# A change to a kernel

A Trainium2 kernel in raw Bass. Each change is traced through the code before it is run; then its result is given, and at the end why.

## The inputs

From the reference program:

~~~python
D_MODEL = 1024
BATCH = 1
SEQ = 1024
DEPTH = 1
D_LRU = 1024
LRU_HEADS = 16
LRU_BW = D_LRU // LRU_HEADS
RG_C = 8.0
CONV_K = 4
D_SSD = 1024
SSD_HEAD_DIM = 64
SSD_HEADS = D_SSD // SSD_HEAD_DIM
SSD_GROUPS = 4
SSD_STATE = 128
SSD_CHUNK = 128
SSD_CONV_DIM = D_SSD + 2 * SSD_GROUPS * SSD_STATE
D_MIX = D_LRU + D_SSD
IN_COLS = 2 * D_LRU + D_SSD + SSD_CONV_DIM + SSD_HEADS
MOE_GROUPS = 4
EXPERTS_PER_GROUP = 8
N_EXPERTS = MOE_GROUPS * EXPERTS_PER_GROUP
TOP_K = 2
D_EXPERT = 512
MOE_BLOCK = 128
EPS = 1e-6
kernel_name = "hybrid_rglru_ssd_hmoe_trunk"
~~~

The reference program's inputs, by name, type and shape:

~~~text
x: float32 [1, 1024, 1024]
norm_mix: float32 [1, 1024]
w_in: float32 [1, 1024, 5136]
lru_conv_w: float32 [1, 4, 1024]
lru_conv_b: float32 [1, 1024]
lru_wa: float32 [1, 16, 64, 64]
lru_ba: float32 [1, 16, 64]
lru_wx: float32 [1, 16, 64, 64]
lru_bx: float32 [1, 16, 64]
lru_lambda: float32 [1, 1024]
lru_norm: float32 [1, 1024]
ssd_conv_w: float32 [1, 4, 2048]
ssd_conv_b: float32 [1, 2048]
ssd_dt_bias: float32 [1, 16]
ssd_a_log: float32 [1, 16]
ssd_d: float32 [1, 16]
ssd_norm: float32 [1, 1024]
w_out: float32 [1, 2048, 1024]
norm_ffn: float32 [1, 1024]
w_coarse: float32 [1, 1024, 4]
b_coarse: float32 [1, 4]
w_fine: float32 [1, 4, 1024, 8]
b_fine: float32 [1, 4, 8]
w_gate: float32 [1, 32, 1024, 512]
w_up: float32 [1, 32, 1024, 512]
w_down: float32 [1, 32, 512, 1024]
final_norm: float32 [1024]
~~~

## The kernel

This version passes the check below. Parts that the changes do not touch are left out, as marked.

~~~python
from contextlib import ExitStack
import numpy as np
import concourse.bass as bass
from concourse import mybir
F32 = mybir.dt.float32
I32 = mybir.dt.int32
ALU = mybir.AluOpType
ACT = mybir.ActivationFunctionType
AX_X = mybir.AxisListType.X
P = 128
D = 1024
SEQ = 1024
KT = D // P
TT = SEQ // P
NH = 16
HD = 64
NG = 4
CONV_K = 4
MG, EG = 4, 8
NE = MG * EG
DE = 512
EPS = 1e-6
DT_COL = 5 * D
N_IN = DT_COL // P
T_GATE, T_Z, T_XBC = 8, 16, 24
NR = MG + NE
MAX_OVER = 15
NBLK = NE + MAX_OVER + 1
CH = KT + DE // P
PV_SIZES = dict(norm_mix=8, lru_cw=32, lru_cb=8, lru_ba=8, lru_bx=8, lam=8, lru_norm=8,
                ssd_norm=8, ssd_cw=64, ssd_cb=16, ssd_d=8)
PV = {}
for _n, _s in PV_SIZES.items():
    PV[_n] = sum(PV_SIZES[m] for m in list(PV_SIZES)[:list(PV_SIZES).index(_n)])
NPV = sum(PV_SIZES.values())
class Steps:
    def __init__(self, eng, sem):
        self.eng, self.sem, self.done, self.turn = eng, sem, 0, None
    def link(self, ins):
        ins.then_inc(self.sem, 1)
        self.done += 1
        self.eng.wait_ge(self.sem, self.done if self.turn is None else self.turn + self.done)
    def begin(self, i, per):
        self.turn, self.first, self.per = i * per, self.done, per
    def end(self, trips):
        assert self.done - self.first == self.per, (self.done - self.first, self.per)
        self.turn, self.done = None, self.first + trips * self.per
def link(eng, ins, sem, value):
    ins.then_inc(sem, 1)
    eng.wait_ge(sem, value)
def build(nc, a):
    with ExitStack() as ctx:
        def sb(name, shape, dt=F32):
            return ctx.enter_context(nc.sbuf_tensor(name, shape, dt))
        def sem(name):
            return ctx.enter_context(nc.semaphore(name))
        def dram(name, shape):
            return nc.dram_tensor(name, shape, F32).ap()
        acs_d, ea_d = dram("acs_d", [NH, SEQ]), dram("ea_d", [NH, SEQ])
        h2_d, y_d = dram("h2_d", [SEQ, D]), dram("y_d", [2 * SEQ, D])
        ps = ctx.enter_context(nc.psum_tensor("ps", [P, 8, 512], F32))
        def pair(b):
            return ps[:, b:b + 2, :].rearrange("p b n -> p (b n)")
        hT = sb("hT", [P, KT, SEQ])
        XBC = sb("XBC", [P, 16, SEQ])
        HR = sb("HR", [P, KT, SEQ])
        pv = sb("pv", [P, NPV])
        ident = sb("ident", [P, P])
        ones = sb("ones", [P, P])
        prep = sb("prep", [P, 4, 8])
        eps = sb("eps", [P, 2])
        stat = sb("stat", [P, 8, 16])
        scratch = sb("scratch", [P, 18944])
        def area(at, *dims):
            n = int(np.prod(dims))
            assert at + n <= 18944, (at, dims)
            t = scratch[:, at:at + n]
            if len(dims) == 2:
                return t.rearrange("p (a b) -> p a b", b=dims[1])
            if len(dims) == 3:
                return t.rearrange("p (a b c) -> p a b c", b=dims[1], c=dims[2])
            return t
        win = area(0, 3, KT * P)
        xall = area(3072, KT, D)
# ... lines 85 to 88 left out
        DT, ACS, WD, EA = (area(9216 + 1024 * k, D)[0:NH, :] for k in range(4))
# ... lines 90 to 95 left out
        U, XE, XO = area(3072, D), area(4096, D), area(5120, D)
        TR, TI, AA, TG = (area(k, D) for k in (6144, 7168, 8192, 14720))
        A2 = area(15744, D)
        Q = area(16768, D)
        wblk = area(17792, 2, P)
        XC = area(3072, 12, P)
        L = [area(4608, NH, P), area(6656, NH, P)]
        EAB = area(8704, KT, P)
        XDT, XW = area(9728, D), area(10752, D)
        BT, SM = area(11776, NG, P), area(12288, NG, P)
        STATE, YT = area(12800, D), area(13824, D)
        G, SQ = area(14848, D), area(15872, D)
        ACCL = area(17000, D)
# ... lines 109 to 111 left out
        Z = [area(3072, D), area(4096, D)]
        ACCS = area(5120, D)
        WO_L, WO_S = XBC[:, 8:16, :], hT[:, :, :]
        X2 = area(6144, TT, D)
        XR = [area(0, D), area(1024, D)]
        H2 = [area(2048, D), area(3072, D)]
        H2T = area(4096, KT, P)
        wr = area(14336, KT, NR)
        LG = area(14624, TT, NR)
        nrow = area(14912, 2 * D + NR)
        cst = sb("cst", [P, 128 + 16 + 8 + 8 + 128])
        tab_f = sb("tab_f", [P, 2, NBLK])
        tab_i = sb("tab_i", [P, 2, NBLK], I32)
        iota, rowid1 = cst[:, 0:P], cst[:, P:P + 16]
        tokid, falling = cst[:, P + 16:P + 24], cst[:, P + 24:P + 32]
        above = cst[:, P + 32:2 * P + 32]
        over = sb("over", [P, 16])
        over_i = sb("over_i", [P, 16], I32)
        wts = sb("wts", [P, 2, TT])
        const_in, late_in = sem("const_in"), sem("late_in")
        x_in = [sem(f"x_in{t}") for t in range(TT)]
        act_step, dve_step, pool_step = sem("act_step"), sem("dve_step"), sem("pool_step")
        par_done = sem("par_done")
        dev_ready, inv_ready, xn_ready, xt_ready, ht_done = map(
            sem, ("dev_ready", "inv_ready", "xn_ready", "xt_ready", "ht_done"))
        dt_mm, dt_v, sp_arg, sp_exp, dt_ready, scr_out, dec_ready = map(
            sem, ("dt_mm", "dt_v", "sp_arg", "sp_exp", "dt_ready", "scr_out", "dec_ready"))
        w_in_sem = [sem(f"w_in{s}") for s in range(3)]
        wblk_in = sem("wblk_in")
        wc_in = [sem("wc_in0"), sem("wc_in1")]
        lru_mm, xe_mm, xo_mm, gt_mm = map(sem, ("lru_mm", "xe_mm", "xo_mm", "gt_mm"))
        tap_u, tap_e, tap_o, u_ready, cv_e, cv_o = map(
            sem, ("tap_u", "tap_e", "tap_o", "u_ready", "cv_e", "cv_o"))
# ... lines 145 to 151 left out
        xw_ready, sm_ready, diff_ready, min_ready, e_ready, m_ready, st_upd, comb = map(
            sem, ("xw_ready", "sm_ready", "diff_ready", "min_ready", "e_ready", "m_ready",
                  "st_upd", "comb"))
        bt_ready, g_act, lru_g, sql, accl, xd_ready, lru_w = map(
            sem, ("bt_ready", "g_act", "lru_g", "sql", "accl", "xd_ready", "lru_w"))
        z_in = [sem("z_in0"), sem("z_in1")]
# ... lines 158 to 161 left out
        ss_mm, devo, invo = sem("ss_mm"), sem("devo"), sem("invo")
        wol_mm, wos_mm, x2_l, x2_s = map(sem, ("wol_mm", "wos_mm", "x2_l", "x2_s"))
        dev2, inv2, h2_ready = sem("dev2"), sem("inv2"), sem("h2_ready")
        h2_out = [sem("h2_out0"), sem("h2_out1")]
        ht2_mm, ht2_act, lg_mm, lg_done = map(sem, ("ht2_mm", "ht2_act", "lg_mm", "lg_done"))
        rt = XBC[:, 8:16, :].rearrange("p a n -> p (a n)")
        at = [0]
        def route_tile(*dims):
            n = int(np.prod(dims))
            t = rt[:, at[0]:at[0] + n]
            at[0] += n
            if len(dims) == 2:
                return t.rearrange("p (a b) -> p a b", b=dims[1])
            if len(dims) == 3:
                return t.rearrange("p (a b c) -> p a b c", b=dims[1], c=dims[2])
            return t
        r_eq, r_pos, r_oh = (route_tile(TT, MG) for _ in range(3))
        r_fo = route_tile(TT, MG, EG)
# ... lines 180 to 187 left out
        r_A = route_tile(2 * TT, P)
        r_B = route_tile(2 * TT, 2, NBLK)
        r_ge = route_tile(16, NE)
        rt_arg, rt_exp, rk_in, rk_mm, ab_in, tab_mm, tab_ready = map(
            sem, ("rt_arg", "rt_exp", "rk_in", "rk_mm", "ab_in", "tab_mm", "tab_ready"))
        ring = [HR[:, j, :] if j < KT else XBC[:, j - KT, :] for j in range(CH)]
        XB, XT, YB = hT[:, 0, :], hT[:, 1, :], hT[:, 4, :]
        SG, HID, HIDT = hT[:, 2, 0:DE], hT[:, 2, DE:2 * DE], hT[:, 3, 0:DE]
        pad = sb("pad", [P, 2])
        idx_g, idx_s = sb("idx_g", [P, 1], I32), sb("idx_s", [P, 1], I32)
        wch_in = [sem(f"wch_in{j}") for j in range(CH)]
        ch_used, xb_in, xb_mm, xt_act, sg_act, hid_ready, hidt_mm, hidt_done, yb_act, y_out = map(
            sem, ("ch_used", "xb_in", "xb_mm", "xt_act", "sg_act", "hid_ready", "hidt_mm",
                  "hidt_done", "yb_act", "y_out"))
        YL = [XBC[:, 8 + 2 * p:10 + 2 * p, :] for p in range(2)]
        O = [XBC[:, 12 + p, :] for p in range(2)]
        yl_in = [sem("yl_in0"), sem("yl_in1")]
        x3_ready = [sem("x3_ready0"), sem("x3_ready1")]
        dev3, o_ready = sem("dev3"), sem("o_ready")
        out_done = [sem("out_done0"), sem("out_done1")]
        block = ctx.enter_context(nc.Block())
        def param(name, i, k=0):
            return pv[:, bass.ds(i + (PV[name] + k), 1)]
        @block.sync
        def _(sp):
            for t in range(TT):
                sp.dma_start(xall[:, t, :], a["x"][t]).then_inc(x_in[t], 16)
                if t == 1:
# ... lines 216 to 218 left out
                    sp.dma_start(hpar, a["hpar"]).then_inc(const_in, 16)
            def w_tile(slot, tile, signal):
                sp.dma_start(win[:, slot, :], a["win"][bass.ds(tile, 1)].rearrange(
                    "a p n -> p (a n)")).then_inc(signal, 16)
            with sp.Fori(0, 8) as i:
# ... lines 224 to 231 left out
                w_tile(2, i * 2 + (T_XBC + 1), w_in_sem[2])
            sp.dma_start(cst[:, :], a["cst"]).then_inc(late_in, 16)
            sp.wait_ge(lru_done, 8)
            sp.dma_start(tri, a["tri"]).then_inc(late_in, 16)
# ... lines 236 to 240 left out
            with sp.Fori(0, 4) as i:
                for p in range(2):
# ... lines 243 to 245 left out
                    sp.wait_ge(ts_mm, c)
                    sp.dma_start(XC, XBC[:, 0:12, bass.ds(c * P, P)]).then_inc(xc_in, 16)
                    sp.wait_ge(y_mm[p], i)
                    sp.dma_start(L[p], acs_d[:, bass.ds(c * P, P)].partition_broadcast(P)
# ... lines 250 to 267 left out
            sp.wait_ge(accs, 8)
            sp.dma_start(wr, a["wr"]).then_inc(late_in, 16)
            sp.dma_start(nrow, a["nrow"].partition_broadcast(P)).then_inc(late_in, 16)
            for t in range(TT):
                if t >= 2:
                    sp.wait_ge(x2_l, t - 1)
                sp.dma_start(XR[t % 2], a["x"][t]).then_inc(xr_in[t % 2], 16)
                if t >= 1:
                    sp.wait_ge(h2_ready, t)
                    sp.dma_start(h2_d[P * (t - 1):P * t, :], H2[(t - 1) % 2]).then_inc(
                        h2_out[(t - 1) % 2], 16)
            sp.wait_ge(h2_ready, TT)
            sp.dma_start(h2_d[P * (TT - 1):, :], H2[(TT - 1) % 2]).then_inc(
                h2_out[(TT - 1) % 2], 16)
            sp.wait_ge(wol_mm, TT)
            sp.wait_ge(wos_mm, TT)
            def chunk(j, e):
                sp.dma_start(ring[j], a["moe"][bass.ds(e * CH + j, 1)].rearrange(
                    "a p n -> p (a n)")).then_inc(wch_in[j], 16)
            for j in range(CH):
                sp.dma_start(ring[j], a["moe"][j]).then_inc(wch_in[j], 16)
            with sp.Fori(1, NE) as e:
                for j in range(CH):
                    sp.wait_ge(ch_used, e * CH + (j + 1 - CH))
                    chunk(j, e)
            sp.wait_ge(tab_ready, 1)
            n_over = sp.value_load(over_i[0:1, 15:16], min_val=0, max_val=MAX_OVER)
            with sp.Fori(0, MAX_OVER) as o:
                with sp.If(n_over > o):
                    e = sp.value_load(over_i[0:1, bass.ds(o, 1)], min_val=0, max_val=NE - 1)
                    for j in range(CH):
                        sp.wait_ge(ch_used, o * CH + ((NE - 1) * CH + j + 1))
                        chunk(j, e)
            with sp.Fori(0, TT // 2) as i:
                for p in range(2):
                    sp.wait_ge(y_out, n_over * 16 + NE * 16)
                    sp.wait_ge(x3_ready[p], i)
                    sp.dma_start(YL[p], y_d.rearrange("(t p k) d -> t p k d", p=P, k=2)[
                        bass.ds(i * 2 + p, 1)].rearrange("a p k d -> p (a k) d")
                        ).then_inc(yl_in[p], 16)
# ... lines 308 to 310 left out
        def _(pe):
            def project(slot, bank, signal):
                for h in range(2):
                    mm = project_half(slot, bank, h)
                mm.then_inc(signal, 1)
            def project_half(slot, bank, h):
                for k in range(KT):
                    mm = pe.matmul(ps[:, bank + h, :], win[:, slot, k * P:(k + 1) * P],
                                   hT[:, k, h * 512:(h + 1) * 512], start=(k == 0),
                                   stop=(k == KT - 1))
                return mm
# ... lines 322 to 363 left out
            pe.matmul(ps[:, 1, 0:TT * NH], ones[0:NH, :], dd.rearrange("h c k -> h (c k)"),
                      start=True, stop=True).then_inc(prep_mm, 1)
            pe.wait_ge(prep_done, 2)
            pe.wait_ge(cv_o, 8)
# ... lines 368 to 429 left out
            pe.wait_ge(late_in, 64)
            def out_half(t, bank, y, w, signal):
                for h in range(2):
                    for k in range(KT):
                        mm = pe.matmul(ps[:, bank + h, :], y[:, k, t * P:(t + 1) * P],
                                       w[:, k, h * 512:(h + 1) * 512], start=(k == 0),
                                       stop=(k == KT - 1))
                mm.then_inc(signal, 1)
            def turn_h2(t):
                pe.wait_ge(h2_ready, t + 1)
                if t >= 1:
                    pe.wait_ge(ht2_act, t)
                for k in range(KT):
                    mm = pe.transpose(ps[:, 4 + k // 4, (k % 4) * P:(k % 4 + 1) * P],
                                      H2[t % 2][:, k * P:(k + 1) * P], ident[:, :])
                mm.then_inc(ht2_mm, 1)
            def route(t):
                pe.wait_ge(ht2_act, t + 1)
                if t >= 1:
                    pe.wait_ge(lg_done, t)
                for k in range(KT):
                    mm = pe.matmul(ps[:, 6, 0:NR], H2T[:, k, :], wr[:, k, :],
                                   start=(k == 0), stop=(k == KT - 1))
                mm.then_inc(lg_mm, 1)
# ... lines 454 to 474 left out
            pe.matmul(ps[:, 7, TT * NE:TT * NE + NE], ones[:, :], r_tot, start=True,
                      stop=True).then_inc(rk_mm, 1)
            pe.wait_ge(ab_in, 1)
            for n in range(2 * TT):
                mm = pe.matmul(ps[:, 7, 0:2 * NBLK], r_A[:, n, :],
                               r_B[:, n, :, :].rearrange("p a b -> p (a b)"),
                               start=(n == 0), stop=(n == 2 * TT - 1))
            mm.then_inc(tab_mm, 1)
            def turn_rows(count):
                pe.wait_ge(xb_in, count * 16)
                for k in range(KT):
                    mm = pe.transpose(ps[:, 2 + k // 4, (k % 4) * P:(k % 4 + 1) * P],
                                      XB[:, k * P:(k + 1) * P], ident[:, :])
                mm.then_inc(xb_mm, 1)
            def block_products(b):
                pe.wait_ge(xt_act, b + 1)
                pe.wait_ge(hid_ready, b)
                for k in range(KT):
                    pe.wait_ge(wch_in[k], b * 16 + 16)
                    for h in range(2):
                        mm = pe.matmul(ps[:, h, :], XT[:, k * P:(k + 1) * P],
                                       ring[k][:, h * DE:(h + 1) * DE], start=(k == 0),
                                       stop=(k == KT - 1))
                    mm.then_inc(ch_used, 1)
                turn_rows(b + 2)
                pe.wait_ge(hid_ready, b + 1)
                for k in range(DE // P):
                    mm = pe.transpose(ps[:, 4, k * P:(k + 1) * P], HID[:, k * P:(k + 1) * P],
                                      ident[:, :])
                mm.then_inc(hidt_mm, 1)
                pe.wait_ge(hidt_done, b + 1)
                pe.wait_ge(yb_act, b)
                for k in range(DE // P):
                    pe.wait_ge(wch_in[KT + k], b * 16 + 16)
                    for h in range(2):
                        mm = pe.matmul(ps[:, 5 + h, :], HIDT[:, k * P:(k + 1) * P],
                                       ring[KT + k][:, h * 512:(h + 1) * 512],
                                       start=(k == 0), stop=(k == DE // P - 1))
                    mm.then_inc(ch_used, 1)
            turn_rows(1)
            with pe.Fori(0, NE) as b:
                block_products(b)
            n_over = pe.value_load(over_i[0:1, 15:16], min_val=0, max_val=MAX_OVER)
            with pe.Fori(0, MAX_OVER) as o:
                with pe.If(n_over > o):
                    block_products(o + NE)
        @block.scalar
        def _(act):
            st = Steps(act, act_step)
# ... lines 524 to 621 left out
            for t in range(TT):
                act.wait_ge(x2_s, t + 1)
                if t >= 1:
                    act.wait_ge(h2_ready, t)
                st.link(act.activation(ACCS, X2[:, t, :], ACT.Square,
                                       accum_out=stat[:, 0, t:t + 1]))
                link(act, act.activation(stat[:, 1, t:t + 1], stat[:, 0, t:t + 1], ACT.Sqrt,
                                         bias=eps[:, 0:1], scale=1.0 / D), dev2, t + 1)
                act.wait_ge(ht2_mm, t + 1)
                if t >= 1:
                    act.wait_ge(lg_mm, t)
                link(act, act.activation(H2T.rearrange("p k n -> p (k n)"), pair(4), ACT.Copy),
                     ht2_act, t + 1)
            act.wait_ge(rt_arg, 1)
            link(act, act.activation(r_exp, r_exp, ACT.Exp), rt_exp, 1)
            def block_functions(b):
                act.wait_ge(ch_used, b * CH + KT)
                act.wait_ge(hid_ready, b)
                link(act, act.activation(SG, ps[:, 0, :], ACT.Silu), sg_act, b + 1)
                act.wait_ge(xb_mm, b + 2)
                link(act, act.activation(XT, pair(2), ACT.Copy), xt_act, b + 2)
                act.wait_ge(ch_used, b * CH + CH)
                act.wait_ge(y_out, b * 16)
                act.activation(YB, pair(5), ACT.Copy).then_inc(yb_act, 1)
            act.wait_ge(xb_mm, 1)
            link(act, act.activation(XT, pair(2), ACT.Copy), xt_act, 1)
            with act.Fori(0, NE) as b:
                block_functions(b)
            n_over = act.value_load(over_i[0:1, 15:16], min_val=0, max_val=MAX_OVER)
            with act.Fori(0, MAX_OVER) as o:
                with act.If(n_over > o):
                    block_functions(o + NE)
            with act.Fori(0, TT // 2) as i:
                st.begin(i, 2)
                for p in range(2):
                    t = i * 2 + p
                    act.wait_ge(x3_ready[p], i + 1)
                    st.link(act.activation(ACCS, X2[:, bass.ds(t, 1), :].rearrange(
                        "p a n -> p (a n)"), ACT.Square, accum_out=stat[:, 4, p:p + 1]))
                    act.wait_ge(o_ready, t)
                    link(act, act.activation(stat[:, 5, p:p + 1], stat[:, 4, p:p + 1], ACT.Sqrt,
                                             bias=eps[:, 0:1], scale=1.0 / D), dev3, t + 1)
                    act.wait_ge(o_ready, t + 1)
                    act.dma_start(a["out"][bass.ds(t, 1)].rearrange("a p n -> p (a n)"),
                                  O[p]).then_inc(out_done[p], 16)
            st.end(TT // 2)
        @block.vector
        def _(dve):
# ... lines 670 to 686 left out
            def softplus_tail(v, e, s, s2, p, out):
                st.link(dve.tensor_scalar(s, e, 2.0, None, ALU.add))
                st.link(dve.reciprocal(s, s))
                st.link(dve.tensor_tensor(s, s, e, ALU.mult))
                st.link(dve.tensor_tensor(s2, s, s, ALU.mult))
                st.link(dve.tensor_scalar(p, s2, 1.0 / 15, None, ALU.mult))
                for n in (13, 11, 9, 7, 5, 3):
                    st.link(dve.scalar_tensor_tensor(p, p, 1.0 / n, s2, ALU.add, ALU.mult))
                st.link(dve.scalar_tensor_tensor(p, p, 1.0, s, ALU.add, ALU.mult))
                st.link(dve.tensor_scalar(p, p, 2.0, None, ALU.mult))
                st.link(dve.scalar_tensor_tensor(out, v, 0.0, p, ALU.max, ALU.add))
# ... lines 698 to 723 left out
            link(dve, dve.tensor_tensor(
                dd, ident[0:NH, 0:NH].unsqueeze(1).to_broadcast([NH, TT, NH]),
                dec16.unsqueeze(2).to_broadcast([NH, TT, NH]), ALU.mult), dt_ready, 1)
            def taps(acc, bank, name, i, stride, last_sem, count, col=0):
                for back in (1, 2, 3):
                    w = param(name, i, stride * (3 - back) + col)
                    ins = dve.scalar_tensor_tensor(
                        acc[:, back:], pair(bank)[:, 0:SEQ - back], w, acc[:, back:],
                        ALU.mult, ALU.add)
                    if back < 3:
                        st.link(ins)
                    else:
                        link(dve, ins, last_sem, count)
# ... lines 737 to 813 left out
            def logits(t):
                dve.wait_ge(lg_mm, t + 1)
                link(dve, dve.tensor_tensor(LG[:, t, :], ps[:, 6, 0:NR], nrow[:, 2 * D:],
                                            ALU.add), lg_done, t + 1)
# ... lines 818 to 841 left out
            def first_max(vals, w, mx, eq, pos, out):
                st.link(dve.tensor_reduce(mx, vals, AX_X, ALU.max))
                st.link(dve.tensor_tensor(eq, vals, b3(mx, w), ALU.is_equal))
                st.link(dve.tensor_tensor(pos, eq, falling[:, 0:w].unsqueeze(1)
                                          .to_broadcast([P, TT, w]), ALU.mult))
                st.link(dve.tensor_reduce(r_pm, pos, AX_X, ALU.max))
                st.link(dve.tensor_tensor(out, pos, b3(r_pm, w), ALU.is_equal))
# ... lines 849 to 879 left out
            def per_choice(table, out):
                for k in range(2):
                    st.link(dve.tensor_tensor(r_tmp, r_M[k], table, ALU.mult))
                    st.link(dve.tensor_reduce(out[:, k * TT:(k + 1) * TT], r_tmp, AX_X, ALU.add))
            def multiples(vals, op, out):
                st.link(dve.tensor_scalar(out, vals, float(P), None, op))
                for m in range(2, TT):
                    st.link(dve.scalar_tensor_tensor(out, vals, float(P * m), out, op, ALU.add))
# ... lines 888 to 915 left out
            st.link(dve.tensor_tensor(r_ge, iota[:, 0:16].unsqueeze(2).to_broadcast([P, 16, NE]),
                                      r_oinc.unsqueeze(1).to_broadcast([P, 16, NE]), ALU.is_ge))
            st.link(dve.tensor_reduce(over[:, :], r_ge, AX_X, ALU.add))
            st.link(dve.tensor_scalar(over[:, :], over[:, :], NE - 1.0, None, ALU.min))
            st.link(dve.tensor_copy(over[:, 15:16], r_oinc[:, NE - 1:NE]))
            st.link(dve.tensor_copy(over_i[:, :], over[:, :]))
            dve.wait_ge(tab_mm, 1)
            st.link(dve.tensor_scalar(tab_f[:, 0, :], ps[:, 7, 0:NBLK], 0.0, 8192.0,
                                      ALU.is_equal, ALU.mult))
            st.link(dve.scalar_tensor_tensor(tab_f[:, 0, :], ps[:, 7, 0:NBLK], -1.0,
                                             tab_f[:, 0, :], ALU.add, ALU.add))
            st.link(dve.tensor_copy(tab_f[:, 1, :], ps[:, 7, NBLK:2 * NBLK]))
            link(dve, dve.tensor_copy(tab_i[:, :, :], tab_f[:, :, :]), tab_ready, 1)
            def block_parts(b):
                dve.wait_ge(sg_act, b + 1)
                link(dve, dve.tensor_tensor(HID, SG, ps[:, 1, :], ALU.mult), hid_ready, b + 1)
                dve.wait_ge(hidt_mm, b + 1)
                dve.tensor_copy(HIDT, ps[:, 4, :]).then_inc(hidt_done, 1)
            with dve.Fori(0, NE) as b:
                block_parts(b)
            n_over = dve.value_load(over_i[0:1, 15:16], min_val=0, max_val=MAX_OVER)
            with dve.Fori(0, MAX_OVER) as o:
                with dve.If(n_over > o):
                    block_parts(o + NE)
            with dve.Fori(0, TT // 2) as i:
                st.begin(i, 4)
                for p in range(2):
                    t = i * 2 + p
                    x2 = X2[:, bass.ds(t, 1), :].rearrange("p a n -> p (a n)")
                    dve.wait_ge(yl_in[p], i * 16 + 16)
                    st.link(dve.scalar_tensor_tensor(x2, YL[p][:, 0, :],
                                                     wts[:, 0, bass.ds(t, 1)], x2,
                                                     ALU.mult, ALU.add))
                    link(dve, dve.scalar_tensor_tensor(x2, YL[p][:, 1, :],
                                                       wts[:, 1, bass.ds(t, 1)], x2,
                                                       ALU.mult, ALU.add), x3_ready[p], i + 1)
                    dve.wait_ge(dev3, t + 1)
# ... lines 953 to 959 left out
        def _(pool):
# ... lines 961 to 980 left out
            pool.wait_ge(y_mm[1], 4)
            st.link(pool.memset(ACCS, 0.0))
            with pool.Fori(0, 8) as j:
                pool.wait_ge(sqs, j + 1)
                link(pool, pool.tensor_tensor(ACCS, ACCS, SQ, ALU.add), accs, j + 1)
            pool.wait_ge(tab_ready, 1)
            pool.wait_ge(h2_out[0], 16 * TT // 2)
            pool.wait_ge(h2_out[1], 16 * TT // 2)
            pool.wait_ge(wos_mm, TT)
            one = ones[:, 0:1]
            def gather(b, count):
                st.link(pool.tensor_copy(idx_g[:, :], tab_i[:, 1, bass.ds(b, 1)]))
                pool.tensor_tensor(pad[:, 0:1], one, one, ALU.mult)
                pool.indirect_dma_start(
                    out=XB, out_offset=None, in_=h2_d,
                    in_offset=bass.IndirectOffsetOnAxis(ap=idx_g[:, 0:1], axis=0)).then_inc(xb_in, 16)
            def block_rows(b):
                pool.wait_ge(xb_mm, b + 1)
                gather(b + 1, b + 2)
                pool.wait_ge(yb_act, b + 1)
                pool.wait_ge(y_out, b * 16)
                st.link(pool.tensor_copy(idx_s[:, :], tab_i[:, 0, bass.ds(b, 1)]))
                pool.tensor_tensor(pad[:, 1:2], one, one, ALU.mult)
                pool.indirect_dma_start(
                    out=y_d, out_offset=bass.IndirectOffsetOnAxis(ap=idx_s[:, 0:1], axis=0),
                    in_=YB, in_offset=None, bounds_check=2 * SEQ - 1,
                    oob_is_err=False).then_inc(y_out, 16)
            gather(0, 1)
            with pool.Fori(0, NE) as b:
                st.begin(b, 2)
                block_rows(b)
            st.end(NE)
            pool.wait_ge(tab_ready, 1)
            n_over = pool.value_load(over_i[0:1, 15:16], min_val=0, max_val=MAX_OVER)
            with pool.Fori(0, MAX_OVER) as o:
                with pool.If(n_over > o):
                    st.begin(o, 2)
                    block_rows(o + NE)
            pool.wait_ge(y_out, n_over * 16 + NE * 16)
            pool.wait_ge(scr_out, 32)
def kernel(**inputs):
    import concourse.bacc as bacc
    from concourse.bass_utils import run_bass_kernel_spmd
    f = {k: np.asarray(v) for k, v in inputs.items()}
    rows = lambda v: v.reshape(-1, P).T
    w_in = f["w_in"][0]
    win = w_in[:, :DT_COL].reshape(KT, P, N_IN, P).transpose(2, 1, 0, 3).reshape(N_IN, P, KT * P)
    wdt = w_in[:, DT_COL:].reshape(KT, P, NH).transpose(1, 0, 2)
    wblk = np.zeros((KT, P, 2, P), np.float32)
    for g, name in enumerate(("lru_wa", "lru_wx")):
        for q in range(2):
            s = slice(HD * q, HD * (q + 1))
            wblk[:, s, g, s] = f[name][0].reshape(KT, 2, HD, HD)[:, q]
    pv = np.concatenate([
        rows(f["norm_mix"][0]), rows(f["lru_conv_w"][0]), rows(f["lru_conv_b"][0]),
        rows(f["lru_ba"][0].reshape(-1)), rows(f["lru_bx"][0].reshape(-1)),
        rows(f["lru_lambda"][0]), rows(f["lru_norm"][0]), rows(f["ssd_norm"][0]),
        rows(f["ssd_conv_w"][0]), rows(f["ssd_conv_b"][0]),
        rows(np.repeat(f["ssd_d"][0], HD))], axis=1)
    hpar = np.stack([f["ssd_dt_bias"][0], f["ssd_a_log"][0]], axis=1)
    wout = f["w_out"][0].reshape(2 * KT, P, D).transpose(1, 0, 2)
    fine = f["w_fine"][0].transpose(1, 0, 2).reshape(D, NE)
    wr = np.concatenate([f["w_coarse"][0], fine], axis=1).reshape(KT, P, NR).transpose(1, 0, 2)
    nrow = np.concatenate([f["norm_ffn"][0], f["final_norm"], f["b_coarse"][0],
                           f["b_fine"][0].reshape(-1)])
    gu = np.stack([f["w_gate"][0].reshape(NE, KT, P, DE), f["w_up"][0].reshape(NE, KT, P, DE)],
                  axis=3).reshape(NE, KT, P, 2 * DE)
    moe = np.concatenate([gu, f["w_down"][0].reshape(NE, DE // P, P, D)], axis=1)
    n = np.arange(P, dtype=np.float32)
    tok = np.arange(TT)[None, :] * P + np.arange(P)[:, None]
    cst = np.concatenate([
        np.broadcast_to(n, (P, P)), 2 * tok + 1, 2 * tok + 2, tok,
        np.broadcast_to(EG - np.arange(EG), (P, EG)), n[:, None] < n[None, :]],
        axis=1).astype(np.float32)
    tri = (n[None, :] >= n[:, None]).astype(np.float32)
    arrays = {
        "x": f["x"].reshape(TT, P, D), "win": win, "wdt": wdt, "wblk": wblk, "pv": pv,
        "hpar": hpar, "wout": wout, "wr": wr, "nrow": nrow, "moe": moe.reshape(NE * CH, P, D),
        "cst": cst, "tri": tri, "ident": np.eye(P, dtype=np.float32)}
    nc = bacc.Bacc("TRN2", target_bir_lowering=False, num_devices=1)
    a, feeds = {}, {}
    for name, v in arrays.items():
        feeds["in_" + name] = np.ascontiguousarray(v)
        a[name] = nc.dram_tensor("in_" + name, v.shape, F32, kind="ExternalInput").ap()
    a["out"] = nc.dram_tensor("out_x", (TT, P, D), F32, kind="ExternalOutput").ap()
    build(nc, a)
    r = run_bass_kernel_spmd(nc, [feeds], core_ids=[0])
    return r.results[0]["out_x"].reshape(1, SEQ, D)
~~~

## The check

Each version is built for the chip and then run in the instruction-level simulator with its race detector on. The run must end, and the outputs must be finite and agree with the reference within bounds. A version can fail by a data race, a semaphore race, a deadlock, NaN or inf, wrong values, a read of memory that it has not written, or a refusal by the build. The simulator fills memory that was never written with NaN and refuses most reads of bytes that still belong to an earlier tile. The race detector takes semaphore waits and drains, with what follows from them, as order. Queue order serves between TensorE's matmuls and transposes, except in the row-tile case below; on another engine it does not order a compute instruction's write after an earlier compute instruction's read, whatever the distance. It also counts as data races, when nothing orders them, two engines on one PSUM bank and 32-partition quadrant, reads included; two matmuls from different row tiles of one tiling mode into one bank and quadrant; and two Pool instructions in which different Q7 cores both read or both write the same 16 partitions, the cores being counted from each operand's start partition. A wait on an engine's compute instruction covers its earlier compute instructions. Most reads of SBUF or PSUM bytes last written under another tensor's name are refused, padding included.

## Change 1, to the kernel above

~~~diff
--- before.py
+++ after.py
@@ -3,6 +3,7 @@
 import concourse.bass as bass
 from concourse import mybir
 F32 = mybir.dt.float32
+F32R = mybir.dt.float32r
 I32 = mybir.dt.int32
 ALU = mybir.AluOpType
 ACT = mybir.ActivationFunctionType
@@ -27,6 +28,11 @@
 MAX_OVER = 15
 NBLK = NE + MAX_OVER + 1
 CH = KT + DE // P
+KD = DE // P
+HL = 6
+GU_AT, DN_AT = KT - CH, KT
+DN_LAST = (NE - 1) * CH + KT
+OVER_AT = NE * CH
 PV_SIZES = dict(norm_mix=8, lru_cw=32, lru_cb=8, lru_ba=8, lru_bx=8, lam=8, lru_norm=8,
                 ssd_norm=8, ssd_cw=64, ssd_cb=16, ssd_d=8)
 PV = {}
@@ -61,16 +67,27 @@
         ps = ctx.enter_context(nc.psum_tensor("ps", [P, 8, 512], F32))
         def pair(b):
             return ps[:, b:b + 2, :].rearrange("p b n -> p (b n)")
-        hT = sb("hT", [P, KT, SEQ])
-        XBC = sb("XBC", [P, 16, SEQ])
-        HR = sb("HR", [P, KT, SEQ])
         pv = sb("pv", [P, NPV])
         ident = sb("ident", [P, P])
         ones = sb("ones", [P, P])
         prep = sb("prep", [P, 4, 8])
         eps = sb("eps", [P, 2])
         stat = sb("stat", [P, 8, 16])
-        scratch = sb("scratch", [P, 18944])
+        cst = sb("cst", [P, 128 + 16 + 8 + 8 + 128])
+        tab_f = sb("tab_f", [P, 2, NBLK])
+        tab_i = sb("tab_i", [P, 2, NBLK], I32)
+        over = sb("over", [P, 16])
+        over_i = sb("over_i", [P, 16], I32)
+        wts = sb("wts", [P, 2, TT])
+        pad = sb("pad", [P, 2])
+        idx_g, idx_s = sb("idx_g", [P, 1], I32), sb("idx_s", [P, 1], I32)
+        mixer = ExitStack()
+        def mixer_sb(name, shape):
+            return mixer.enter_context(nc.sbuf_tensor(name, shape, F32))
+        hT = mixer_sb("hT", [P, KT, SEQ])
+        XBC = mixer_sb("XBC", [P, 16, SEQ])
+        HR = mixer_sb("HR", [P, KT, SEQ])
+        scratch = mixer_sb("scratch", [P, 18944])
         def area(at, *dims):
             n = int(np.prod(dims))
             assert at + n <= 18944, (at, dims)
@@ -112,22 +129,32 @@
         Z = [area(3072, D), area(4096, D)]
         ACCS = area(5120, D)
         WO_L, WO_S = XBC[:, 8:16, :], hT[:, :, :]
-        X2 = area(6144, TT, D)
         XR = [area(0, D), area(1024, D)]
         H2 = [area(2048, D), area(3072, D)]
         H2T = area(4096, KT, P)
-        wr = area(14336, KT, NR)
-        LG = area(14624, TT, NR)
-        nrow = area(14912, 2 * D + NR)
-        cst = sb("cst", [P, 128 + 16 + 8 + 8 + 128])
-        tab_f = sb("tab_f", [P, 2, NBLK])
-        tab_i = sb("tab_i", [P, 2, NBLK], I32)
         iota, rowid1 = cst[:, 0:P], cst[:, P:P + 16]
         tokid, falling = cst[:, P + 16:P + 24], cst[:, P + 24:P + 32]
         above = cst[:, P + 32:2 * P + 32]
-        over = sb("over", [P, 16])
-        over_i = sb("over_i", [P, 16], I32)
-        wts = sb("wts", [P, 2, TT])
+        mixer.close()
+        XB, YB, SGH = sb("XB", [P, D]), sb("YB", [P, D]), sb("SGH", [P, 2 * DE])
+        SG, HID = SGH[:, 0:DE], SGH[:, DE:2 * DE]
+        XTH, XTL = sb("XTH", [P, D], F32R), sb("XTL", [P, D], F32R)
+        HTH, HTL = sb("HTH", [P, DE], F32R), sb("HTL", [P, DE], F32R)
+        split_a = sb("split_a", [P, 2, D], F32R)
+        ring_dn = sb("ring_dn", [P, KD, D])
+        split_b = sb("split_b", [P, 4, D], F32R)
+        late = sb("late", [P, 8, D])
+        ring_gu = sb("ring_gu", [P, KT, D])
+        split_c = sb("split_c", [P, 6, D], F32R)
+        stay = sb("stay", [P, 18944 - 6 * D])
+        ring = [ring_gu[:, j, :] if j < KT else ring_dn[:, j - KT, :] for j in range(CH)]
+        parts = [t[:, n, :] for t, m in ((split_a, 2), (split_b, 4), (split_c, 6))
+                 for n in range(m)]
+        WH, WL = parts[0::2], parts[1::2]
+        X2 = stay[:, 0:TT * D].rearrange("p (t d) -> p t d", d=D)
+        wr = stay[:, 8192:8192 + KT * NR].rearrange("p (k n) -> p k n", n=NR)
+        LG = stay[:, 8480:8480 + TT * NR].rearrange("p (t n) -> p t n", n=NR)
+        nrow = stay[:, 8768:8768 + 2 * D + NR]
         const_in, late_in = sem("const_in"), sem("late_in")
         x_in = [sem(f"x_in{t}") for t in range(TT)]
         act_step, dve_step, pool_step = sem("act_step"), sem("dve_step"), sem("pool_step")
@@ -164,7 +191,7 @@
         dev2, inv2, h2_ready = sem("dev2"), sem("inv2"), sem("h2_ready")
         h2_out = [sem("h2_out0"), sem("h2_out1")]
         ht2_mm, ht2_act, lg_mm, lg_done = map(sem, ("ht2_mm", "ht2_act", "lg_mm", "lg_done"))
-        rt = XBC[:, 8:16, :].rearrange("p a n -> p (a n)")
+        rt = late[:, :, :].rearrange("p a n -> p (a n)")
         at = [0]
         def route_tile(*dims):
             n = int(np.prod(dims))
@@ -190,17 +217,15 @@
         r_ge = route_tile(16, NE)
         rt_arg, rt_exp, rk_in, rk_mm, ab_in, tab_mm, tab_ready = map(
             sem, ("rt_arg", "rt_exp", "rk_in", "rk_mm", "ab_in", "tab_mm", "tab_ready"))
-        ring = [HR[:, j, :] if j < KT else XBC[:, j - KT, :] for j in range(CH)]
-        XB, XT, YB = hT[:, 0, :], hT[:, 1, :], hT[:, 4, :]
-        SG, HID, HIDT = hT[:, 2, 0:DE], hT[:, 2, DE:2 * DE], hT[:, 3, 0:DE]
-        pad = sb("pad", [P, 2])
-        idx_g, idx_s = sb("idx_g", [P, 1], I32), sb("idx_s", [P, 1], I32)
         wch_in = [sem(f"wch_in{j}") for j in range(CH)]
-        ch_used, xb_in, xb_mm, xt_act, sg_act, hid_ready, hidt_mm, hidt_done, yb_act, y_out = map(
-            sem, ("ch_used", "xb_in", "xb_mm", "xt_act", "sg_act", "hid_ready", "hidt_mm",
-                  "hidt_done", "yb_act", "y_out"))
-        YL = [XBC[:, 8 + 2 * p:10 + 2 * p, :] for p in range(2)]
-        O = [XBC[:, 12 + p, :] for p in range(2)]
+        hi_made, lo_made, ch_used, xb_in, xb_mm, xt_hi, xt_lo, sg_act, hid_ready = map(
+            sem, ("hi_made", "lo_made", "ch_used", "xb_in", "xb_mm", "xt_hi", "xt_lo", "sg_act",
+                  "hid_ready"))
+        hidt_mm, ht_hi, ht_lo, yb_act, y_out = map(
+            sem, ("hidt_mm", "ht_hi", "ht_lo", "yb_act", "y_out"))
+        YL = [late[:, 2 * p:2 * p + 2, :] for p in range(2)]
+        O = [late[:, 4 + p, :] for p in range(2)]
+        FSQ = late[:, 6, :]
         yl_in = [sem("yl_in0"), sem("yl_in1")]
         x3_ready = [sem("x3_ready0"), sem("x3_ready1")]
         dev3, o_ready = sem("dev3"), sem("o_ready")
@@ -281,23 +306,34 @@
                 h2_out[(TT - 1) % 2], 16)
             sp.wait_ge(wol_mm, TT)
             sp.wait_ge(wos_mm, TT)
-            def chunk(j, e):
+            def load(j, e):
                 sp.dma_start(ring[j], a["moe"][bass.ds(e * CH + j, 1)].rearrange(
                     "a p n -> p (a n)")).then_inc(wch_in[j], 16)
-            for j in range(CH):
+            for j in range(KT):
                 sp.dma_start(ring[j], a["moe"][j]).then_inc(wch_in[j], 16)
-            with sp.Fori(1, NE) as e:
-                for j in range(CH):
-                    sp.wait_ge(ch_used, e * CH + (j + 1 - CH))
-                    chunk(j, e)
+            for j in range(KT):
+                sp.wait_ge(lo_made, j + 1)
+                sp.dma_start(ring[j], a["moe"][CH + j]).then_inc(wch_in[j], 16)
+            for j in range(KT, CH):
+                sp.dma_start(ring[j], a["moe"][j]).then_inc(wch_in[j], 16)
+            with sp.Fori(2, NE) as e:
+                for j in range(KT):
+                    sp.wait_ge(lo_made, e * CH + (GU_AT - CH + j + 1))
+                    load(j, e)
+                for j in range(KT, CH):
+                    sp.wait_ge(lo_made, e * CH + (DN_AT - 2 * CH + j + 1))
+                    load(j, e - 1)
+            for j in range(KT, CH):
+                sp.wait_ge(lo_made, (NE - 1) * CH + DN_AT - CH + j + 1)
+                sp.dma_start(ring[j], a["moe"][(NE - 1) * CH + j]).then_inc(wch_in[j], 16)
             sp.wait_ge(tab_ready, 1)
             n_over = sp.value_load(over_i[0:1, 15:16], min_val=0, max_val=MAX_OVER)
             with sp.Fori(0, MAX_OVER) as o:
                 with sp.If(n_over > o):
                     e = sp.value_load(over_i[0:1, bass.ds(o, 1)], min_val=0, max_val=NE - 1)
                     for j in range(CH):
-                        sp.wait_ge(ch_used, o * CH + ((NE - 1) * CH + j + 1))
-                        chunk(j, e)
+                        sp.wait_ge(lo_made, o * CH + (OVER_AT - CH + 1 + j))
+                        load(j, e)
             with sp.Fori(0, TT // 2) as i:
                 for p in range(2):
                     sp.wait_ge(y_out, n_over * 16 + NE * 16)
@@ -486,38 +522,48 @@
                     mm = pe.transpose(ps[:, 2 + k // 4, (k % 4) * P:(k % 4 + 1) * P],
                                       XB[:, k * P:(k + 1) * P], ident[:, :])
                 mm.then_inc(xb_mm, 1)
-            def block_products(b):
-                pe.wait_ge(xt_act, b + 1)
+            def split_product(bank, hi, lo, k, at, slot, last):
+                pe.wait_ge(lo_made, at + 1)
+                rows = slice(k * P, (k + 1) * P)
+                for n, (x, w) in enumerate(((hi, WH), (hi, WL), (lo, WH))):
+                    for h in range(2):
+                        mm = pe.matmul(ps[:, bank + h, :], x[:, rows],
+                                       w[slot % HL][:, h * 512:(h + 1) * 512],
+                                       start=(k == 0 and n == 0), stop=(last and n == 2))
+                mm.then_inc(ch_used, 1)
+            def gate_up(b, at, slot):
+                pe.wait_ge(xt_lo, b + 1)
                 pe.wait_ge(hid_ready, b)
                 for k in range(KT):
-                    pe.wait_ge(wch_in[k], b * 16 + 16)
-                    for h in range(2):
-                        mm = pe.matmul(ps[:, h, :], XT[:, k * P:(k + 1) * P],
-                                       ring[k][:, h * DE:(h + 1) * DE], start=(k == 0),
-                                       stop=(k == KT - 1))
-                    mm.then_inc(ch_used, 1)
-                turn_rows(b + 2)
+                    split_product(0, XTH, XTL, k, at + k, slot + k, k == KT - 1)
+            def down(b, at, slot):
+                pe.wait_ge(ht_lo, b + 1)
+                pe.wait_ge(yb_act, b)
+                for k in range(KD):
+                    split_product(5, HTH, HTL, k, at + k, slot + k, k == KD - 1)
+            def turn_hidden(b):
                 pe.wait_ge(hid_ready, b + 1)
-                for k in range(DE // P):
+                for k in range(KD):
                     mm = pe.transpose(ps[:, 4, k * P:(k + 1) * P], HID[:, k * P:(k + 1) * P],
                                       ident[:, :])
                 mm.then_inc(hidt_mm, 1)
-                pe.wait_ge(hidt_done, b + 1)
-                pe.wait_ge(yb_act, b)
-                for k in range(DE // P):
-                    pe.wait_ge(wch_in[KT + k], b * 16 + 16)
-                    for h in range(2):
-                        mm = pe.matmul(ps[:, 5 + h, :], HIDT[:, k * P:(k + 1) * P],
-                                       ring[KT + k][:, h * 512:(h + 1) * 512],
-                                       start=(k == 0), stop=(k == DE // P - 1))
-                    mm.then_inc(ch_used, 1)
             turn_rows(1)
-            with pe.Fori(0, NE) as b:
-                block_products(b)
+            gate_up(0, 0, 0)
+            turn_rows(2)
+            turn_hidden(0)
+            with pe.Fori(1, NE) as b:
+                gate_up(b, b * CH + GU_AT, GU_AT)
+                turn_rows(b + 2)
+                down(b - 1, b * CH + DN_AT - CH + KT, DN_AT - CH + KT)
+                turn_hidden(b)
+            down(NE - 1, DN_LAST, DN_LAST)
             n_over = pe.value_load(over_i[0:1, 15:16], min_val=0, max_val=MAX_OVER)
             with pe.Fori(0, MAX_OVER) as o:
                 with pe.If(n_over > o):
-                    block_products(o + NE)
+                    gate_up(o + NE, o * CH + OVER_AT, 0)
+                    turn_rows(o + (NE + 2))
+                    turn_hidden(o + NE)
+                    down(o + NE, o * CH + (OVER_AT + KT), KT)
         @block.scalar
         def _(act):
             st = Steps(act, act_step)
@@ -634,29 +680,69 @@
                      ht2_act, t + 1)
             act.wait_ge(rt_arg, 1)
             link(act, act.activation(r_exp, r_exp, ACT.Exp), rt_exp, 1)
-            def block_functions(b):
-                act.wait_ge(ch_used, b * CH + KT)
-                act.wait_ge(hid_ready, b)
-                link(act, act.activation(SG, ps[:, 0, :], ACT.Silu), sg_act, b + 1)
-                act.wait_ge(xb_mm, b + 2)
-                link(act, act.activation(XT, pair(2), ACT.Copy), xt_act, b + 2)
-                act.wait_ge(ch_used, b * CH + CH)
+            def to_hi(j, b, at, slot):
+                act.wait_ge(wch_in[j], b * 16 + 16)
+                if not (isinstance(at, int) and at < HL):
+                    act.wait_ge(ch_used, at + (1 - HL))
+                act.activation(WH[slot % HL], ring[j], ACT.Copy).then_inc(hi_made, 1)
+            def gates(b, used):
+                act.wait_ge(ch_used, used)
+                if not (isinstance(b, int) and b == 0):
+                    act.wait_ge(hid_ready, b)
+                act.activation(SG, ps[:, 0, :], ACT.Silu).then_inc(sg_act, 1)
+            def rows_hi(b):
+                act.wait_ge(xb_mm, b + 1)
+                act.activation(XTH[:, :], pair(2), ACT.Copy).then_inc(xt_hi, 1)
+            def hidden_hi(b):
+                act.wait_ge(hidt_mm, b + 1)
+                act.activation(HTH[:, :], ps[:, 4, :], ACT.Copy).then_inc(ht_hi, 1)
+            def rows_out(b, used):
+                act.wait_ge(ch_used, used)
                 act.wait_ge(y_out, b * 16)
-                act.activation(YB, pair(5), ACT.Copy).then_inc(yb_act, 1)
-            act.wait_ge(xb_mm, 1)
-            link(act, act.activation(XT, pair(2), ACT.Copy), xt_act, 1)
-            with act.Fori(0, NE) as b:
-                block_functions(b)
+                act.activation(YB[:, :], pair(5), ACT.Copy).then_inc(yb_act, 1)
+            rows_hi(0)
+            for j in range(KT):
+                to_hi(j, 0, j, j)
+            gates(0, KT)
+            rows_hi(1)
+            for j in range(KT // 2):
+                to_hi(j, 1, CH + GU_AT + j, GU_AT + j)
+            hidden_hi(0)
+            def turn(b, last):
+                for j in range(KT // 2, KT):
+                    to_hi(j, b, b * CH + (GU_AT + j), GU_AT + j)
+                for j in range(KT, CH):
+                    to_hi(j, b - 1, b * CH + (DN_AT - CH + j), DN_AT - CH + j)
+                gates(b, b * CH + (GU_AT + KT))
+                rows_hi(b + 1)
+                if not last:
+                    for j in range(KT // 2):
+                        to_hi(j, b + 1, b * CH + (CH + GU_AT + j), GU_AT + j)
+                hidden_hi(b)
+                rows_out(b - 1, b * CH + DN_AT)
+            with act.Fori(1, NE - 1) as b:
+                turn(b, False)
+            turn(NE - 1, True)
+            for j in range(KT, CH):
+                to_hi(j, NE - 1, DN_LAST - KT + j, DN_LAST - KT + j)
+            rows_out(NE - 1, DN_LAST + KD)
             n_over = act.value_load(over_i[0:1, 15:16], min_val=0, max_val=MAX_OVER)
             with act.Fori(0, MAX_OVER) as o:
                 with act.If(n_over > o):
-                    block_functions(o + NE)
+                    for j in range(KT):
+                        to_hi(j, o + NE, o * CH + (OVER_AT + j), j)
+                    gates(o + NE, o * CH + (OVER_AT + KT))
+                    rows_hi(o + (NE + 1))
+                    for j in range(KT, CH):
+                        to_hi(j, o + NE, o * CH + (OVER_AT + j), j)
+                    hidden_hi(o + NE)
+                    rows_out(o + NE, o * CH + (OVER_AT + CH))
             with act.Fori(0, TT // 2) as i:
                 st.begin(i, 2)
                 for p in range(2):
                     t = i * 2 + p
                     act.wait_ge(x3_ready[p], i + 1)
-                    st.link(act.activation(ACCS, X2[:, bass.ds(t, 1), :].rearrange(
+                    st.link(act.activation(FSQ, X2[:, bass.ds(t, 1), :].rearrange(
                         "p a n -> p (a n)"), ACT.Square, accum_out=stat[:, 4, p:p + 1]))
                     act.wait_ge(o_ready, t)
                     link(act, act.activation(stat[:, 5, p:p + 1], stat[:, 4, p:p + 1], ACT.Sqrt,
@@ -926,17 +1012,55 @@
                                              tab_f[:, 0, :], ALU.add, ALU.add))
             st.link(dve.tensor_copy(tab_f[:, 1, :], ps[:, 7, NBLK:2 * NBLK]))
             link(dve, dve.tensor_copy(tab_i[:, :, :], tab_f[:, :, :]), tab_ready, 1)
-            def block_parts(b):
+            def to_lo(j, at, slot):
+                dve.wait_ge(hi_made, at + 1)
+                dve.tensor_tensor(WL[slot % HL], ring[j], WH[slot % HL].bitcast(F32),
+                                  ALU.subtract).then_inc(lo_made, 1)
+            def hidden(b):
                 dve.wait_ge(sg_act, b + 1)
-                link(dve, dve.tensor_tensor(HID, SG, ps[:, 1, :], ALU.mult), hid_ready, b + 1)
-                dve.wait_ge(hidt_mm, b + 1)
-                dve.tensor_copy(HIDT, ps[:, 4, :]).then_inc(hidt_done, 1)
-            with dve.Fori(0, NE) as b:
-                block_parts(b)
+                dve.tensor_tensor(HID, SG, ps[:, 1, :], ALU.mult).then_inc(hid_ready, 1)
+            def rows_lo(b):
+                dve.wait_ge(xt_hi, b + 1)
+                dve.tensor_tensor(XTL[:, :], pair(2), XTH[:, :].bitcast(F32),
+                                  ALU.subtract).then_inc(xt_lo, 1)
+            def hidden_lo(b):
+                dve.wait_ge(ht_hi, b + 1)
+                dve.tensor_tensor(HTL[:, :], ps[:, 4, :], HTH[:, :].bitcast(F32),
+                                  ALU.subtract).then_inc(ht_lo, 1)
+            rows_lo(0)
+            for j in range(KT):
+                to_lo(j, j, j)
+            hidden(0)
+            rows_lo(1)
+            for j in range(KT // 2):
+                to_lo(j, CH + GU_AT + j, GU_AT + j)
+            hidden_lo(0)
+            def turn(b, last):
+                for j in range(KT // 2, KT):
+                    to_lo(j, b * CH + (GU_AT + j), GU_AT + j)
+                for j in range(KT, CH):
+                    to_lo(j, b * CH + (DN_AT - CH + j), DN_AT - CH + j)
+                hidden(b)
+                rows_lo(b + 1)
+                if not last:
+                    for j in range(KT // 2):
+                        to_lo(j, b * CH + (CH + GU_AT + j), GU_AT + j)
+                hidden_lo(b)
+            with dve.Fori(1, NE - 1) as b:
+                turn(b, False)
+            turn(NE - 1, True)
+            for j in range(KT, CH):
+                to_lo(j, DN_LAST - KT + j, DN_LAST - KT + j)
             n_over = dve.value_load(over_i[0:1, 15:16], min_val=0, max_val=MAX_OVER)
             with dve.Fori(0, MAX_OVER) as o:
                 with dve.If(n_over > o):
-                    block_parts(o + NE)
+                    for j in range(KT):
+                        to_lo(j, o * CH + (OVER_AT + j), j)
+                    hidden(o + NE)
+                    rows_lo(o + (NE + 1))
+                    for j in range(KT, CH):
+                        to_lo(j, o * CH + (OVER_AT + j), j)
+                    hidden_lo(o + NE)
             with dve.Fori(0, TT // 2) as i:
                 st.begin(i, 4)
                 for p in range(2):
@@ -988,34 +1112,38 @@
             pool.wait_ge(h2_out[1], 16 * TT // 2)
             pool.wait_ge(wos_mm, TT)
             one = ones[:, 0:1]
-            def gather(b, count):
+            def gather(b):
+                if not (isinstance(b, int) and b == 0):
+                    pool.wait_ge(xb_mm, b)
                 st.link(pool.tensor_copy(idx_g[:, :], tab_i[:, 1, bass.ds(b, 1)]))
                 pool.tensor_tensor(pad[:, 0:1], one, one, ALU.mult)
                 pool.indirect_dma_start(
-                    out=XB, out_offset=None, in_=h2_d,
-                    in_offset=bass.IndirectOffsetOnAxis(ap=idx_g[:, 0:1], axis=0)).then_inc(xb_in, 16)
-            def block_rows(b):
-                pool.wait_ge(xb_mm, b + 1)
-                gather(b + 1, b + 2)
+                    out=XB[:, :], out_offset=None, in_=h2_d,
+                    in_offset=bass.IndirectOffsetOnAxis(ap=idx_g[:, 0:1], axis=0)
+                    ).then_inc(xb_in, 16)
+            def scatter(b):
                 pool.wait_ge(yb_act, b + 1)
                 pool.wait_ge(y_out, b * 16)
                 st.link(pool.tensor_copy(idx_s[:, :], tab_i[:, 0, bass.ds(b, 1)]))
                 pool.tensor_tensor(pad[:, 1:2], one, one, ALU.mult)
                 pool.indirect_dma_start(
                     out=y_d, out_offset=bass.IndirectOffsetOnAxis(ap=idx_s[:, 0:1], axis=0),
-                    in_=YB, in_offset=None, bounds_check=2 * SEQ - 1,
+                    in_=YB[:, :], in_offset=None, bounds_check=2 * SEQ - 1,
                     oob_is_err=False).then_inc(y_out, 16)
-            gather(0, 1)
-            with pool.Fori(0, NE) as b:
-                st.begin(b, 2)
-                block_rows(b)
-            st.end(NE)
-            pool.wait_ge(tab_ready, 1)
+            gather(0)
+            gather(1)
+            with pool.Fori(1, NE) as b:
+                st.begin(b - 1, 2)
+                gather(b + 1)
+                scatter(b - 1)
+            st.end(NE - 1)
+            scatter(NE - 1)
             n_over = pool.value_load(over_i[0:1, 15:16], min_val=0, max_val=MAX_OVER)
             with pool.Fori(0, MAX_OVER) as o:
                 with pool.If(n_over > o):
                     st.begin(o, 2)
-                    block_rows(o + NE)
+                    gather(o + (NE + 1))
+                    scatter(o + NE)
             pool.wait_ge(y_out, n_over * 16 + NE * 16)
             pool.wait_ge(scr_out, 32)
 def kernel(**inputs):
~~~

### Trace

1. The diff, hunk by hunk.
   - Constants: `F32R`, `KD`=4, `HL`=6, `GU_AT`=-4, `DN_AT`=8, `DN_LAST`=380, `OVER_AT`=384.
   - SBUF: small tensors are allocated first. `hT`, `XBC`, `HR` and `scratch` go on `mixer`, which is closed; new tensors overlay them.
   - `rt`, `YL`, `O` and the new `FSQ` go to `late`. `X2`, `wr`, `LG` and `nrow` go to `stay`.
   - Semaphores: `hi_made`, `lo_made`, `xt_hi`, `xt_lo`, `ht_hi`, `ht_lo` replace `xt_act` and `hidt_done`.
   - sync: weight loads are gated on `lo_made`.
   - PE: three F32R products per half; down lags gate-up by one block. Banks 0-1, 2-3, 4 and 5-6.
   - ACT: high parts and evacuations. DVE: low parts. Pool: gather runs ahead of scatter.

2. Does the new layout fit? Freed per partition: 32768 + 65536 + 32768 + 75776 = 206848 bytes. New: `XB`, `YB`, `SGH`, `XTH`, `XTL` at 4096 each, `HTH`, `HTL` at 2048 each and `split_a` 8192 make 32768; `ring_dn` 16384, `split_b` 16384 and `late` 32768 make 65536; `ring_gu` 32768; `split_c` 24576 and `stay` 51200 make 75776. The total is identical, and the small tensors have only moved. It fits exactly where the old kernel fitted.

3. Which old bytes lie under which new name? In allocation order, `late` is `XBC[:, 8:16]`, `ring_gu` is `HR`, and `split_c` is scratch words 0-6143 (`XR`, `H2`, `H2T`, `ACCS`). `stay` begins at word 6144, so `X2` at 0, `wr` at 8192 (14336-6144), `LG` at 8480 and `nrow` at 8768 keep their addresses. Their lifetimes against the mixer are those of the old aliases.

4. Does any read meet bytes written under another name? `wr` and `nrow` are filled by DMA under `stay`. `LG` is written by `logits`, `XB` by the gather, the rings by DMA, `SG`/`HID` by ACT/DVE, and `YL` by DMA. `FSQ` is only written. The first writes of `X2` and some route tiles are in left-out lines; a tile read there before its write would already have given the old routing stale weights. Nothing printed reads an unwritten name.

5. Can the split buffers be written while old users remain? ACT's first new action is `rows_hi(0)`, which waits `xb_mm` 1. That comes from `turn_rows(1)`, after all PE output and routing products, and after `xb_in` 16. The gather behind it waited `tab_ready`, both `h2_out` totals and `wos_mm`. So `XR`, `H2`, `H2T` and the `hT` weights are finished. DVE waits `xt_hi` or `hi_made`. `ring_gu` loads follow `wol_mm` and `wos_mm`; `ring_dn` loads follow `lo_made`. Ordered.

6. Do the chunk numbers agree on all engines? PE uses `gate_up(0)` 0-7. Trip 1: gate-up at 12-4=8..15, down(0) at 12+8-12+8=16..19. Trip 2: 20..27, 28..31. Trip 31: 368..375, 376..379; last down 380..383; overflow starts at 384. ACT issues 0..7, 8..11, then in turn 1: 12..15, 16..19, 20..23. Turn 31 issues 372..379, then `DN_LAST - KT + j` with j=8 gives 380. DVE follows the same order. `hi_made >= at+1` and `lo_made >= at+1` therefore name the right chunk.

7. Do slots agree, with negative numbers too? Chunk 8: 8%6=2, and (-4)%6=2 in Python. Chunk 16: 16%6=4, PE slot 8-12+8=4 and ACT slot -4+8=4. A trip adds 12, a multiple of 6. 380%6=2 uses `DN_LAST` itself; 384%6=0 uses slot 0. They agree.

8. Is `WH`/`WL` reused too soon? `act.wait_ge(ch_used, at + (1 - HL))` for chunk 6 waits 1, for chunk 20 waits 15: the product of chunk at-6 is complete. That product waited `lo_made`, so DVE's read of the old `WH` is also over. DVE writes `WL` only after `hi_made`, inheriting this.

9. Ring refills. For e=2, j=0 sync waits 24-16+1=9, the low part of chunk 8 (gate-up of expert 1). For j=8 it waits 24+(8-24+9)=17, chunk 16 (down of expert 0). The tail waits 372+8-12+9=377, down of expert 30 at 376. Overflow o=0 waits 373+j: for j=8 that is 381, chunk 380; for j=0 it exceeds the needed 369. `lo_made` implies ACT's read of the ring. Each `wch_in[j]` has one load in flight, and `b*16+16` matches.

10. PSUM banks and activation tiles.
   - Bank 0/1: gate-up b waits `hid_ready` b; that DVE product waited `sg_act`.
   - Banks 2/3: `turn_rows(b+2)` follows gate-up b, which waited `xt_lo` b+1; DVE reads after `xt_hi`, so ACT and DVE do not meet there.
   - Bank 4: `turn_hidden(b)` follows `down(b-1)`, which waited `ht_lo` b.
   - Banks 5/6: `down` waits `yb_act`.
   - `XTH` is rewritten after `xb_mm` b+2, past gate-up b; `HTH` after `hidt_mm` b+1, past down b-1. `HID` is rewritten behind `sg_act`, past the preceding transpose. Each closes.

11. Can the reordered engines lock? Turn 1 is tightest: ACT's chunk 23 waits `ch_used` 18, so PE must run part of down(0) while ACT still has `hidden_hi(1)` and `rows_out(0)` ahead. Down(0) needs `ht_lo` 1 (prologue), `yb_act` 0 and low parts up to 19, all issued before DVE's `hidden(1)`. Then `hidden_hi(1)` waits `turn_hidden(1)`, whose `hid_ready` 2 needs `gates(1)`, already issued. `rows_out(0)` waits 20. Sync loads gu 1, dn 0, gu 2 in the order needed. Pool in trip b waits `xb_mm` b+1 from PE trip b-1, then `yb_act` b from ACT turn b. The next gather(b+2) is needed only by PE trip b+1. No cycle.

12. Tail and overflow. `turn_rows(33)` uses gather(32); overflow `turn_rows(34)` uses gather(33). The greatest index is 14+33=47, below `NBLK`=48. `gate_up(32)` waits `xt_lo` 33, made by `rows_lo(32)` in turn 31. Within overflow, chunks 392..395 wait `ch_used` 387..390, supplied by gate-up. `rows_out` waits 396 for o=0. All reached.

13. Pool steps: two links per trip with `st.begin(b - 1, 2)`, then `end(NE - 1)` adds 62, then one link for `scatter(31)`. Counts match. `idx_g` is rewritten after `xb_mm`, `idx_s` and `YB` after `y_out`. The dropped `tab_ready` wait is covered by Pool's earlier one.

14. Legality and numbers. Each DVE subtract has one PSUM input at most, which the Trainium skill's PSUM page requires, and SBUF inputs all start at partition 0. Writes to F32R tiles come from ACT/DVE, both matmul operands are F32R, and each output is one bank of 512. `start` occurs once per bank, at k=0, n=0. High×high, high×low and low×high leave only a low×low remainder, small against the bounds. Transposes and routing stay F32. How strictly the builder treats F32R the Trainium skill does not say.

15. No fault survives. The riskiest access is ACT's overwrite of `WH[slot % HL]` while PE lags; `ch_used >= at-5` closes it. Remaining doubt is the overlay under left-out lines and F32R handling. The forecast is a pass.

Verdict before the run: it passes the check (chance of passing: 84 in 100).

### Result

The version passed the check.

## Why change 1 passed

A near version deadlocked:

~~~text
DeadlockException: Deadlock detected!
simulate(): machine quiescent with 23 timeline(s) still parked — deadlock:
  core 0 I-1703: parked on SemWait { wait: SyncWait { sync_type: semaphore, id: 230, ant_name: Some("xb_in"), wait_mode: sem_ge_reg, wait_value: None, wait_reg: Some("PE_tmp_1700") }, receive_overhead_ns: 29 }
  core 0 I-2476: parked on SemWait { wait: SyncWait { sync_type: semaphore, id: 231, ant_name: Some("xb_mm"), wait_mode: sem_ge_reg, wait_value: None, wait_reg: Some("Activation_tmp_2473") }, receive_overhead_ns: 8 }
[cut]
~~~

From that version to this one:

~~~diff
--- before.py
+++ after.py
@@ -1113,13 +1113,14 @@
             pool.wait_ge(wos_mm, TT)
             one = ones[:, 0:1]
-            def gather(b, count):
+            def gather(b):
+                if not (isinstance(b, int) and b == 0):
+                    pool.wait_ge(xb_mm, b)
                 st.link(pool.tensor_copy(idx_g[:, :], tab_i[:, 1, bass.ds(b, 1)]))
                 pool.tensor_tensor(pad[:, 0:1], one, one, ALU.mult)
                 pool.indirect_dma_start(
                     out=XB[:, :], out_offset=None, in_=h2_d,
-                    in_offset=bass.IndirectOffsetOnAxis(ap=idx_g[:, 0:1], axis=0)).then_inc(xb_in, 16)
-            def block_rows(b):
-                pool.wait_ge(xb_mm, b + 1)
-                gather(b + 1, b + 2)
+                    in_offset=bass.IndirectOffsetOnAxis(ap=idx_g[:, 0:1], axis=0)
+                    ).then_inc(xb_in, 16)
+            def scatter(b):
                 pool.wait_ge(yb_act, b + 1)
                 pool.wait_ge(y_out, b * 16)
@@ -1130,15 +1131,18 @@
                     in_=YB[:, :], in_offset=None, bounds_check=2 * SEQ - 1,
                     oob_is_err=False).then_inc(y_out, 16)
-            gather(0, 1)
-            with pool.Fori(0, NE) as b:
-                st.begin(b, 2)
-                block_rows(b)
-            st.end(NE)
-            pool.wait_ge(tab_ready, 1)
+            gather(0)
+            gather(1)
+            with pool.Fori(1, NE) as b:
+                st.begin(b - 1, 2)
+                gather(b + 1)
+                scatter(b - 1)
+            st.end(NE - 1)
+            scatter(NE - 1)
             n_over = pool.value_load(over_i[0:1, 15:16], min_val=0, max_val=MAX_OVER)
             with pool.Fori(0, MAX_OVER) as o:
                 with pool.If(n_over > o):
                     st.begin(o, 2)
-                    block_rows(o + NE)
+                    gather(o + (NE + 1))
+                    scatter(o + NE)
             pool.wait_ge(y_out, n_over * 16 + NE * 16)
             pool.wait_ge(scr_out, 32)
~~~

The down product now lags gate-up by one block, so the place most likely to break was Pool's order.

ACT's `turn(b, last)` runs `rows_hi(b + 1)` before `rows_out(b - 1, ...)`. In turn 1, `rows_hi(2)` waits `xb_mm` 3. That comes from PE's `turn_rows(3)`, which waits `xb_in` 48, the increment of gather(2). Pool trip 1 issues `gather(b + 1)`, which is gather(2), before `scatter(b - 1)` waits `yb_act` 1. The chain therefore closes.

The near version kept `block_rows(b)`: in trip 0 it issued the gather of block 1, then waited `yb_act` 1 for scatter 0. The gather of block 2 lay in the next trip. But `yb_act` 1 comes from `rows_out(0)`, after `rows_hi(2)`, which needs that gather. Pool, PE and ACT form a cycle.

The message shows PE parked on `xb_in` and ACT on `xb_mm`, both with register wait values, as inside a loop. That fits. The trip is likely the first; Pool's own wait is in the cut part.

The rule comes from the code: an in-order queue must not wait on a result that needs its own later instruction.

On a chip. No chip run of this version is shown, and a pass in the simulator leaves that open.

The trace in hindsight. The forecast was right. Step 11 decided it: Pool in trip b waits `xb_mm` b+1 and `yb_act` b, and gather(b+2) is needed only by PE trip b+1. It leaves implicit that gather(b+1), issued before `scatter(b - 1)`, feeds `rows_hi(b + 1)`.

The recount agrees on 206848 bytes, chunk 380 in slot 2, 23-5=18 for `ch_used`, 377 for the tail load, index 47 below 48, and 62 Pool links.

Step 4 rested partly on left-out route tiles, and step 14 on an estimate of the split's accuracy and on F32R handling. The pass settles these doubts for the check only.

To carry over. When a change makes one stage lag another by a block, recheck every in-order queue that feeds both: the load for the leading stage must be issued before the wait for the lagging stage's result, traced through the first loop trip.
